# A change to a kernel

A Trainium2 kernel in raw Bass. Each change is traced through the code before it is run; then its result is given, and at the end why.

## The inputs

From the reference program:

~~~python
D_MODEL = 1024
BATCH = 1
SEQ = 1024
DEPTH = 2
GRID_W = 64
CTX_LEN = 256
HEAD_DIM = 64
ROPE_THETA = 10000.0
NORM_EPS = 1e-6
Q_BLOCK = 128
A_HEADS = 4
A_KV_HEADS = 2
B_HEADS = 4
B_QK_DIM = 32
B_V_DIM = 2 * B_QK_DIM
C_HEADS = 8
C_HEAD = 64
C_WIDTH = C_HEADS * C_HEAD
C_DECAY_LORA = 64
C_ICL_LORA = 64
C_GATE_LORA = 128
N_DIR = 2
C_GN_EPS = 64e-5
A_Q = A_HEADS * HEAD_DIM
A_KV = A_KV_HEADS * HEAD_DIM
B_Q = B_HEADS * 2 * B_QK_DIM
B_V = B_HEADS * B_V_DIM
C_SLICE = 3 * C_WIDTH + N_DIR * C_DECAY_LORA + N_DIR * C_ICL_LORA + C_GATE_LORA
IN_SPLITS = (A_Q, A_Q + A_KV, A_Q + 2 * A_KV, A_Q + 2 * A_KV + B_Q, A_Q + 2 * A_KV + 2 * B_Q, A_Q + 2 * A_KV + 2 * B_Q + B_V)
IN_WIDTH = A_Q + 2 * A_KV + 2 * B_Q + B_V + C_SLICE
MIX_WIDTH = A_HEADS * HEAD_DIM + B_HEADS * B_V_DIM + C_WIDTH
N_GROUPS = 4
EXPERTS_PER_GROUP = 8
N_EXPERTS = N_GROUPS * EXPERTS_PER_GROUP
TOP_K = 2
EXPERT_FF = 512
EXPERT_BLOCK = 128
~~~

The reference program's inputs, by name, type and shape:

~~~text
x: float32 [1, 1024, 1024]
c: float32 [1, 1024]
ctx: float32 [1, 256, 1024]
c_ctx: float32 [1024]
w_mod: float32 [2, 1024, 6144]
b_mod: float32 [2, 6144]
g_mix: float32 [2, 1024]
g_ffn: float32 [2, 1024]
w_in: float32 [2, 1024, 3200]
a_q_gain: float32 [2, 64]
a_k_gain: float32 [2, 64]
b_lq1: float32 [2, 32]
b_lk1: float32 [2, 32]
b_lq2: float32 [2, 32]
b_lk2: float32 [2, 32]
b_subln: float32 [2, 64]
c_mu: float32 [2, 1920]
c_w0: float32 [2, 2, 512]
c_w2: float32 [2, 2, 64, 512]
c_a0: float32 [2, 2, 512]
c_a2: float32 [2, 2, 64, 512]
c_g2: float32 [2, 128, 512]
c_k_k: float32 [2, 512]
c_k_a: float32 [2, 512]
c_r_k: float32 [2, 8, 64]
c_ln_w: float32 [2, 512]
c_ln_b: float32 [2, 512]
w_out: float32 [2, 1024, 1024]
r_w_group: float32 [2, 1024, 4]
r_b_group: float32 [2, 4]
r_w_expert: float32 [2, 1024, 32]
r_b_expert: float32 [2, 32]
e_w1: float32 [2, 32, 1024, 512]
e_w3: float32 [2, 32, 1024, 512]
e_w2: float32 [2, 32, 512, 1024]
g_final: float32 [1024]
~~~

## The kernel

This version passes the check below. Parts that the changes do not touch are left out, as marked.

~~~python
from contextlib import ExitStack, contextmanager
import numpy as np
import concourse.bass as bass
from concourse import mybir
F32 = mybir.dt.float32
I32 = mybir.dt.int32
U32 = mybir.dt.uint32
ALU = mybir.AluOpType
ACT = mybir.ActivationFunctionType
AX = mybir.AxisListType
ds = bass.ds
P = 128
D = 1024
DT = D // P
DEPTH = 2
# ... lines 16 to 18 left out
NT = TOK // P
CT = CTX // P
# ... lines 21 to 26 left out
CW = 512
CH = 8
# ... lines 29 to 37 left out
ORDER = [["62", "22", "4", "4", "4", "22", "4", "4", "4", "31", "31", "93", "4", "31", "4", "22", "62", "4", "22",
          "4", "31"],
         ["22", "22", "53", "31", "31", "62", "31", "22", "62", "31", "4", "31", "4", "31", "4", "22", "4", "31"]]
BLOCKS = [sum(-(-sum(int(c, 16) for c in g) // 4) for g in o) for o in ORDER]
# ... lines 42 to 48 left out
OVER = -(-max(most_over(layer) for layer in range(DEPTH)) // TRIO) * TRIO
NB = max(BLOCKS) + OVER
C = 64
NC_CTX = CTX // C
NC_LAT = SEQ // C
# ... lines 54 to 63 left out
def phase(nc):
    sems = []
    with ExitStack() as ctx:
        def sb(name, shape, dt=F32):
            return ctx.enter_context(nc.sbuf_tensor(nc_name(name), shape, dt))
        def sem(name):
            s = nc.alloc_semaphore(nc_name(name))
            sems.append(s)
            return s
# ... lines 73 to 76 left out
def nc_name(name):
    _names[name] = _names.get(name, 0) + 1
    return f"{name}_{_names[name]}"
def rows(ap, start, n=P):
    return ap[ds(start, n), :]
def rope_tables():
    def table(dim):
        half = dim // 2
# ... lines 85 to 93 left out
    cb, sb = table(32)
    return np.concatenate([np.tile(ca, 6), np.tile(cb, 16), np.tile(sa, 6), np.tile(sb, 16)], -1)
ROPE_W = 6 * 64 + 16 * 32
def scan_constants():
    i = np.arange(C)
    before = [i[:, None] < i[None, :], i[:, None] > i[None, :]]
# ... lines 100 to 102 left out
    for z in range(NZ):
# ... lines 104 to 106 left out
        half = np.concatenate([incl, excl], 1)
# ... lines 108 to 120 left out
class Net:
    def __init__(self, nc, ins, out):
        self.ins = ins
# ... lines 124 to 126 left out
        self.mod = nc.dram_tensor("s_mod", [DEPTH, 2, 6 * D], F32).ap()
# ... lines 128 to 131 left out
        self.scan = nc.dram_tensor("s_scan", [TOK, 9 * CW], F32).ap()
        self.gb = nc.dram_tensor("s_gb", [TOK, 2 * CW], F32).ap()
# ... lines 134 to 200 stand in the diff
QK_W = A_Q + A_KV + 2 * B_Q
QB = QK_W // P
V_W = A_KV + B_V
CHUNK = 480
C_CHUNKS = [(n, CHUNK) for n in range(0, CS, CHUNK)]
A_CHUNKS = [(n, min(CHUNK, ATT - n)) for n in range(0, ATT, CHUNK)]
def heads_of(ap, n=CH):
    return ap.rearrange("p (h d) -> p h d", d=HD)
def input_projection_phase(nc, net, ps, layer):
    ins = net.ins
    LAST = 2 * NT
    SHIFTED = ((0, 112), (112, P - 1))
    with phase(nc) as (sb, sem):
        ident = sb("ident", [P, P])
        w = sb("w", [P, len(C_CHUNKS), DT, CHUNK])
        FUSE = layer > 0
# ... lines 217 to 235 left out
        small, st, qst = sb("small", [P, 4]), sb("st", [P, 4, CH]), sb("qst", [P, 2, 3, 6])
        minus_half = sb("minus_half", [P, CH])
# ... lines 238 to 246 left out
        w_in = [sem(f"w_in{c}") for c in range(len(C_CHUNKS))]
        x_in, x_used, sq_done, mean_done, root_done, h_done = (
# ... lines 249 to 254 left out
        w_ps, a_ps, g_ps, w_added, a_added, g_done, sig_done, l_done = (
# ... lines 256 to 286 left out
        with nc.Block() as block:
            @block.sync
            def _(sp):
# ... lines 290 to 296 left out
                def load_mod(j):
                    m = net.mod[layer][j]
                    if FUSE:
                        at = net.mod[layer - 1][j][5 * D:6 * D]
                        sp.dma_start(GA[:], at.partition_broadcast(P)).then_inc(ga_in, 16)
                    sp.dma_start(G[:], m[D:2 * D].partition_broadcast(P)).then_inc(g_in[j], 16)
                    sp.dma_start(S[:], m[0:D].partition_broadcast(P)).then_inc(g_in[j], 16)
# ... lines 304 to 374 left out
                for i in range(-1, LAST + 2):
# ... lines 376 to 403 left out
                    if i == -1:
                        for buf, src in consts:
                            sp.dma_start(buf[:], src).then_inc(c_in, 16)
                        for at, n, name in ((0, 4, "a_q_gain"), (4, 2, "a_k_gain")):
                            rep = bc(name).unsqueeze(1).broadcast_to([P, n, HD])
                            sp.dma_start(gains[:, at:at + n, :], rep).then_inc(gains_in, 16)
# ... lines 410 to 419 left out
            def _(pool):
                def gather(t):
                    if t > 0:
                        pool.wait_ge(x_sum, t)
                    for j, y in enumerate((ya, yb)):
                        pool.indirect_dma_start(y[:], None, net.ye,
                                                bass.IndirectOffsetOnAxis(net.row[:, t, j:j + 1], 0)
                                                ).then_inc(y_in, 16)
                if FUSE:
                    gather(0)
                pool.memset(minus_half[:], -0.5).then_inc(half_set, 1)
                if layer == DEPTH - 1:
                    for b in range(CT):
                        pool.memset(po[b][:, 0:CW], 0.0).then_inc(no_r, 1)
# ... lines 434 to 439 stand in the diff
                        pool.wait_ge(po_done, chunks_before(j + 1 if last else j + 2))
                        pool.wait_ge(prev_in[j % 2], 48 * (j // 2 + 1))
                        for a, b in SHIFTED:
                            pool.dma_start(pf[j % 2][a:b, :], po[j % 3][a + 1:b + 1, :], accum_op=ALU.add
# ... lines 444 to 454 stand in the diff
                        if j > 0:
# ... lines 456 to 461 left out
                    if is_tile(j):
# ... lines 463 to 470 left out
                        pool.tensor_tensor(st[:, 2, :], st[:, 1, :], minus_half[:], ALU.pow).then_inc(kroot_done, 1)
# ... lines 472 to 805 left out
GROUPS = 4
# ... lines 807 to 810 left out
def attention_phase(nc, net, ps, layer):
    ins = net.ins
# ... lines 813 to 816 left out
    with phase(nc) as (sb, sem):
# ... lines 818 to 838 left out
        minus_half = sb("minus_half", [P, 4])
# ... lines 840 to 848 left out
        y_mean, y_root, y_done, stored = sem("y_mean"), sem("y_root"), sem("y_done"), sem("stored")
# ... lines 850 to 897 left out
        with nc.Block() as block:
# ... lines 899 to 911 left out
                    def store(i):
                        sp.wait_ge(y_done, pt.tiles(i) + 1)
                        sp.dma_start(rows(net.y, i * P + pt.r0)[:, 0:512], yo[:]).then_inc(stored, 16)
# ... lines 915 to 1065 left out
            def _(pe):
                pe.wait_ge(ident_in, 16)
                for pt in PARTS:
                    def fill(i, par, n, nth):
# ... lines 1070 to 1078 left out
                        for c, k0 in enumerate(range(0, pt.keys, 512)):
                            w = min(512, pt.keys - k0)
                            if r == 0:
                                at, q, kb = slice(64 * (c % 2), 64 * (c % 2) + 64), g, g // 2
                            else:
                                at, q = slice(32 * c, 32 * c + 32), GROUPS + 2 * g + (r - 1)
# ... lines 1085 to 1088 left out
                    def turn_chunk(i, g, kind, c, bank):
# ... lines 1090 to 1094 left out
                        src = p_b0[g % 2] if kind else p_a
# ... lines 1096 to 1099 left out
                    def weigh(i, g, bank):
                        pe.wait_ge(pT_done, pt.turn(i, g, 1, pt.nc - 1) + 1)
                        for t in range(pt.kt):
                            for kind in range(2):
                                v0 = A_KV + HD * (g % GROUPS) if kind else HD * (g % GROUPS // 2)
                                src = pT_b if kind else pT_a[g % 2]
# ... lines 1106 to 1114 left out
                    def tile(i, par, first, last, nth):
# ... lines 1116 to 1123 left out
                        for g in range(GROUPS + last):
                            def claim(kind, c):
                                place = c if kind else pt.a_place(first, g) + c
# ... lines 1127 to 1160 left out
                            if b_turns:
                                place = 2 * pt.nc if g < GROUPS else pt.nc
# ... lines 1163 to 1175 left out
def scan_phase(nc, net, ps, layer):
    ins = net.ins
    PAIR = 2
    TOP = LEVELS - 1
    PAIRS = (NC_CTX + NC_LAT) // PAIR
# ... lines 1181 to 1187 stand in the diff
        ident = sb("ident", [P, P])
        tri = sb("tri", [P, 2 * P])
# ... lines 1190 to 1197 left out
        e_end = [sb(f"e_end{b}", [P, PAIR, CH]) for b in range(2)]
        vu = [sb(f"vu{b}", [P, PAIR, NZ, CH, C]) for b in range(2)]
        rac = [sb(f"rac{b}", [P, PAIR, CH, P]) for b in range(2)]
        kbc = sb("kbc", [P, PAIR, CH, P])
        G = [sb(f"G{b}", [P, PAIR, NZ, CH, P]) for b in range(2)]
        Ym, T, TT = (sb(n, [P, PAIR, CH, C]) for n in ("Ym", "T", "TT"))
        TT1, Ym1 = sb("TT1", [P, PAIR, CH, C]), sb("Ym1", [P, PAIR, CH, C])
        turned0 = sb("turned0", [P, C])
        inv = [sb(f"inv{b}", [P, PAIR, CH, C]) for b in range(2)]
        X = sb("X", [P, CH, C])
# ... lines 1208 to 1213 stand in the diff
        stored = [sem("stored%d" % j) for j in range(PAIR)]
        c_in, ones_set, cums, ends, exps, end_exp, scaled = (
            sem(n) for n in ("c_in", "ones_set", "cums", "ends", "exps", "end_exp", "scaled"))
        turned, rac_done, kbc_done, g_ps, g_done = (
            sem(n) for n in ("turned", "rac_done", "kbc_done", "g_ps", "g_done"))
        y_ps, ym_done, t_ps, t_done, tt_done, top_done, t1_done = (
            sem(n) for n in ("y_ps", "ym_done", "t_ps", "t_done", "tt_done", "top_done", "t1_done"))
        x_ps, x_done, u_ps, u_done, out_ps, out_done, s_ps, s_done = (
# ... lines 1222 to 1228 stand in the diff
            return (l - 1) * PAIR + j
        def steps(step):
            for i in range(PAIRS + 1):
                step(i, i < PAIRS, i > 0, i % 2)
        def outs_before(p):
            return max(p - SILENT, 0)
        with nc.Block() as block:
            @block.sync
            def _(sp):
# ... lines 1238 to 1241 left out
                for z in range(NZ):
                    sp.dma_start(eye2[half[z]], ins["k_ident"][0:C, 0:C]).then_inc(c_in, 16)
                    sp.dma_start(turned0[half[z]], ins["k_levels"][half[1 - z], 0:C]).then_inc(c_in, 16)
# ... lines 1245 to 1247 left out
                def load(i, lat):
                    for j in range(PAIR):
# ... lines 1250 to 1252 left out
                        for z in range(NZ):
                            src = net.scan[ds(row_of(i, j, z, lat), C), :]
                            for dst, c0 in ((lw[half[z], j, :], SCAN_L + z * CW),
# ... lines 1256 to 1258 left out
                                sp.dma_start(dst, src[:, c0:c0 + CW]).then_inc(in_sem[j], 16)
                def load_v(i, par, lat):
# ... lines 1261 to 1264 left out
                    for j in range(PAIR):
                        for z in range(NZ):
                            src = net.scan[ds(row_of(i, j, z, lat), C), :]
                            sp.dma_start(vu[par][half[1 - z], j, z].rearrange("p h c -> p (h c)"),
                                         src[:, SCAN_V:SCAN_V + CW]).then_inc(v_in[par], 16)
                def store(i, lat):
                    if i < SILENT:
                        return
                    for j in range(PAIR):
                        sp.wait_ge(out_done, outs_before(i) * 2 + (j + 1))
                        for z in range(NZ):
                            sp.dma_start(net.yd[z][ds(row_of(i, j, z, lat), C), :], yo[half[z], j, :]
                                         ).then_inc(stored[j], 16)
                load(0, False)
# ... lines 1279 to 1285 stand in the diff
                             ).then_inc(ahead_in, 16)
                for i in range(1, PAIRS - 1):
                    load(i + 1, i + 1 >= NL)
                    store(i - 1, i - 1 >= NL)
                    load_v(i + 1, (i + 1) % 2, i + 1 >= NL)
                store(PAIRS - 2, True)
                store(PAIRS - 1, True)
                sp.wait_ge(ahead_in, 48)
                for j in range(PAIR):
# ... lines 1295 to 1304 stand in the diff
                        pool.dma_start(net.table[name][:], ins["k_" + name].partition_broadcast(P)).then_inc(k_in, 16)
                    pool.dma_start(net.table["j_row"][:], ins["k_j_row"].partition_broadcast(1)).then_inc(k_in, 16)
                    for l in range(DEPTH):
                        br = net.table["br"][:, l]
                        pool.dma_start(br[:, 0:NG], ins["r_b_group"][l].partition_broadcast(P)).then_inc(k_in, 16)
                        pool.dma_start(br[:, NG:], ins["r_b_expert"][l].partition_broadcast(P)).then_inc(k_in, 16)
                        pool.dma_start(net.table["pos_row"][:, l], ins["k_pos"][l].partition_broadcast(NE)
                                       ).then_inc(k_in, 16)
                        pool.dma_start(net.table["room_row"][:, l], ins["k_room"][l].partition_broadcast(NE)
                                       ).then_inc(k_in, 16)
# ... lines 1315 to 1329 stand in the diff
                def step(i, ahead, behind, par):
                    k = i + 1
                    c0 = (i - 1) * PAIR
                    def exp(j, kind):
                        act.wait_ge(cums, i * 4 + (2 * j + kind + 1))
                        dst = kbt[par] if kind else rat
                        act.activation(by_half(dst, j), ps[:, 2 * kind:2 * kind + 2, :].rearrange(
# ... lines 1337 to 1343 stand in the diff
                        act.activation(rac[par][:, j].rearrange("p h c -> p (h c)"),
# ... lines 1345 to 1348 left out
                    def take_x(j):
                        act.wait_ge(x_ps, c0 + (j + 1))
                        act.activation(X[:], bank(bX), ACT.Copy).then_inc(x_done, 1)
                    def take_u(j):
                        act.wait_ge(u_ps, c0 + (j + 1))
                        for z in range(NZ):
                            act.activation(vu[1 - par][half[z], j, z], bank(bU)[half[z]], ACT.Copy).then_inc(u_done, 1)
                    def take_out(j):
# ... lines 1357 to 1359 left out
                        if outs_before(i - 1) > 0:
                            act.wait_ge(stored[j], outs_before(i - 1) * 32)
                        act.activation(yo[:, j, :], ps[:, bO, :], ACT.Copy).then_inc(out_done, 1)
# ... lines 1363 to 1390 left out
            def _(dve):
# ... lines 1392 to 1397 left out
                def step(i, ahead, behind, par):
# ... lines 1399 to 1434 left out
                    def take_top(j):
                        dve.wait_ge(t_ps, i * (TOP * PAIR) + (at_step(TOP, j) + 1))
                        dve.wait_ge(tt_done, i * ((TOP - 1) * PAIR) + (at_step(TOP - 1, j) + 1))
                        dve.tensor_tensor(inv[par][:, j], bank(2 + j), TT[:, j], ALU.add).then_inc(top_done, 1)
                    def advance(j):
                        dve.wait_ge(end_exp, i)
                        dve.wait_ge(s_ps, c0 + (j + 1))
                        dve.tensor_tensor(state[:, 1 - j], state[:, j], bank(bS), ALU.add)
                        dve.drain()
# ... lines 1444 to 1449 stand in the diff
                        turn(0)
                    if behind:
                        advance(0)
                    if ahead:
# ... lines 1454 to 1472 left out
            def _(pe):
                pe.wait_ge(c_in, 128)
                pe.wait_ge(ones_set, 2)
                def step(i, ahead, behind, par):
# ... lines 1477 to 1480 left out
                    def cum(j):
# ... lines 1482 to 1484 left out
                        elif i > 0:
                            pe.wait_ge(top_done, i * PAIR)
                        for kind in range(2):
                            for z in range(NZ):
                                mm = pe.matmul(ps[:, 2 * kind + 1 - z, :], tri[half[z], kind * P:kind * P + P],
                                               lw[half[z], j, :], start=True, stop=True)
                            mm.then_inc(cums, 1)
                    def end():
# ... lines 1493 to 1499 stand in the diff
                    def turn(j):
                        for kind, src in enumerate((rat, kbt[par])):
# ... lines 1502 to 1506 left out
                            for h in range(CH):
# ... lines 1508 to 1550 left out
                    def read_x(j):
                        if j == 0:
                            pe.wait_ge(v_in[1 - par], (i + 1) // 2 * 64)
                            pe.wait_ge(end_exp, i)
# ... lines 1555 to 1566 left out
                    def solve(j):
                        pe.wait_ge(x_done, c0 + (j + 1))
                        if j == 0:
                            pe.wait_ge(top_done, i * PAIR)
                        for h in range(CH):
                            for z in range(NZ):
                                mm = pe.matmul(bank(bU)[half[z], h, :], inv[1 - par][half[z], j, h, :],
                                               X[half[z], h, :], start=True, stop=True)
# ... lines 1575 to 1580 stand in the diff
                                               kbt[1 - par][:, j, h, 1 - z, :],
                                               vu[1 - par][:, j, z, h, :], start=True, stop=True)
                        mm.then_inc(s_ps, 1)
                    def read_out(j):
# ... lines 1585 to 1588 left out
                        for h in range(CH):
                            for z in range(NZ):
                                o = half[1 - z]
                                pe.matmul(bank(bO)[half[z], h, :], rac[1 - par][o, j, h, 0:C], state[o, j, h, :],
                                          start=(h == 0), stop=False, skip_group_check=True)
                        for h in range(CH):
                            for z in range(NZ):
                                mm = pe.matmul(bank(bO)[half[z], h, :], G[1 - par][:, j, z, h, 0:C],
# ... lines 1597 to 1602 stand in the diff
                        read_x(0)
                    if ahead:
# ... lines 1605 to 1607 left out
                    if ahead:
# ... lines 1609 to 1612 left out
                    if ahead:
# ... lines 1614 to 1619 stand in the diff
                        solve(1)
                    if ahead:
# ... lines 1622 to 1625 left out
                        read_out(1)
# ... lines 1627 to 1634 stand in the diff
    T0 = CT if layer == DEPTH - 1 else 0
# ... lines 1636 to 1644 stand in the diff
        lnw, lnb = sb("lnw", [P, CW]), sb("lnb", [P, CW])
# ... lines 1646 to 1650 left out
        x, f = [sb(f"x{b}", [P, D]) for b in range(2)], [sb(f"f{b}", [P, D]) for b in range(2)]
# ... lines 1652 to 1662 stand in the diff
        y_read, y_mid, y_sq, y_var, y_root, y_done = (
# ... lines 1664 to 1667 left out
        YB, FB = 0, 6
        PB = lambda t: 2 + 2 * (t % 2)
# ... lines 1670 to 1672 left out
        with nc.Block() as block:
            @block.sync
            def _(sp):
# ... lines 1676 to 1687 left out
                def load_x(t):
                    b = t % 2
                    seg, at = ("ctx", T0 + t) if cond(t) else ("lat", T0 + t - CT)
                    if t > 1:
                        sp.wait_ge(f_done, t - 1)
                        sp.wait_ge(x_stored[b], 16 * (t // 2))
# ... lines 1694 to 1699 stand in the diff
                    load_y(t)
# ... lines 1701 to 1703 left out
            def _(pool):
                bc = lambda ap: ap.partition_broadcast(P)
                pool.dma_start(lnw[:], bc(ins["c_ln_w"][layer])).then_inc(ln_in, 16)
                pool.dma_start(lnb[:], bc(ins["c_ln_b"][layer])).then_inc(ln_in, 16)
                for j in reversed(range(conds)):
                    pool.dma_start(GA[:, j, :], bc(net.mod[layer][j][2 * D:3 * D])).then_inc(mod_in, 16)
                pool.dma_start(gain[:], bc(ins["g_ffn"][layer])).then_inc(mod_in, 16)
# ... lines 1711 to 1741 stand in the diff
                    act.wait_ge(y_mid, t + 1)
# ... lines 1743 to 1746 left out
                def turn_y(t):
                    act.wait_ge(y_ps, t + 1)
                    act.activation(yT[:], ps[:, YB:YB + 2, :].rearrange("p b (t n) -> p (b t) n", n=P), ACT.Copy
                                   ).then_inc(yT_done, 1)
                def square_x(t):
                    act.wait_ge(x_done, t + 1)
                    act.activation(xg[:], x[t % 2][:], ACT.Square, accum_out=small[:, 0:1]).then_inc(x_sq, 1)
                    act.dma_start(rows(net.x, row0(t)), x[t % 2][:]).then_inc(x_stored[t % 2], 16)
                def root_f(t):
                    act.wait_ge(f_var, t + 1)
                    act.activation(small[:, 2:3], small[:, 1:2], ACT.Sqrt).then_inc(f_root, 1)
# ... lines 1758 to 1780 left out
            def _(dve):
# ... lines 1782 to 1843 left out
                    dve.sem_inc(y_done, 1)
# ... lines 1845 to 1855 stand in the diff
                    if 0 <= t - 1 < n:
# ... lines 1857 to 1863 left out
                    if t == 0:
# ... lines 1865 to 1872 stand in the diff
                        norm_y(t + 2)
# ... lines 1874 to 1877 left out
            def _(pe):
                def turn_y(t):
# ... lines 1880 to 1884 left out
                                          ident[:])
# ... lines 1886 to 1904 stand in the diff
                    tr.then_inc(f_ps, 1)
                def route(t):
                    pe.wait_ge(fT_done, t + 1)
# ... lines 1908 to 1920 stand in the diff
                    if t < n:
# ... lines 1922 to 1924 left out
                    if t + 1 < n:
# ... lines 1926 to 1933 stand in the diff
    blocks, ranks, first_unit = [], [], {}
    for group in ORDER[layer]:
        at, spans = 4 * len(blocks), []
        for c in group:
            r = next(i for i, u in left if u == int(c, 16))
            left.remove((r, int(c, 16)))
            spans.append((len(ranks), at, at + int(c, 16)))
            first_unit[r] = at
# ... lines 1942 to 1955 left out
def expert_phase(nc, net, ps, layer):
    ins = net.ins
# ... lines 1958 to 1966 left out
    with phase(nc) as (sb, sem):
        ident, before, before_e, rev, e_row, m_row, j_row, iota, token, e_col = (
            net.table[s] for s in ("ident", "before", "before_e", "rev", "e_row", "m_row", "j_row", "iota", "token",
                                   "e_col"))
# ... lines 1971 to 2013 left out
        stored = [sem(f"stored{b}") for b in range(2)]
# ... lines 2015 to 2018 left out
        XB, UP, DN, TH = 0, 2, 4, 6
# ... lines 2020 to 2027 left out
        with nc.Block() as block:
            @block.sync
            def _(sp):
# ... lines 2031 to 2035 left out
                def load(w, name, e, done):
                    src = ins[name][layer].rearrange("e (p t) f -> e p (t f)", p=P)[ds(e, 1)]
# ... lines 2038 to 2109 left out
                def store(k, row0, b, free, experts, done):
                    act.wait_ge(down, k + 1)
                    if experts:
                        act.sem_inc(free, experts)
                    act.activation(yo[b][:], ps[:, DN:DN + 2, :], ACT.Copy).then_inc(y_done, 1)
                    act.wait_ge(y_done, k + 1)
                    act.dma_start(rows(net.ye, row0), yo[b][:]).then_inc(done, 16)
# ... lines 2117 to 2403 left out
def combine_phase(nc, net, ps, layer):
    ins = net.ins
# ... lines 2406 to 2408 left out
    AHEAD, XB = 4, 3
# ... lines 2410 to 2417 left out
        small = [sb(f"small{b}", [P, 4]) for b in range(2)]
        y_in = [sem(f"y_in{b}") for b in range(AHEAD)]
        x_in, stored = ([sem(f"{s}{b}") for b in range(XB)] for s in ("x_in", "stored"))
        c_in, y_read, summed, sq_done, var_done, root_done, o_done = (
            sem(s) for s in ("c_in", "y_read", "summed", "sq_done", "var_done", "root_done", "o_done"))
# ... lines 2423 to 2448 left out
                def store(t):
                    act.wait_ge(o_done if last else summed, t + 1)
                    dst = rows(net.out[0], t * P) if last else rows(net.x, row0(t))
                    act.dma_start(dst, result(t)[:]).then_inc(stored[t % XB], 16)
# ... lines 2453 to 2524 left out
def build(nc, ins, out):
    net = Net(nc, ins, out)
    with (nc.psum_tensor("ps", [P, 8, 512], F32) as ps_t, nc.sbuf_tensor("logits", [P, NT, NG + NE], F32) as logits,
          nc.sbuf_tensor("gate", [P, NT, 2], F32) as gate, nc.sbuf_tensor("row", [P, NT, 2], U32) as row,
          nc.sbuf_tensor("blocks", [1, OVER + 1 + NE], I32) as blocks, nc.sbuf_tensor("act", [P, DT, 2], F32) as act):
        ps = ps_t[:]
        net.act = act
        net.logits, net.gate, net.row, net.blocks = logits, gate, row, blocks
# ... lines 2533 to 2538 left out
    for layer in range(DEPTH):
# ... lines 2540 to 2544 left out
def kernel(**inputs):
# ... lines 2546 to 2548 left out
    arrays, ins = {}, {}
    for name, a in {**{n: inputs[n] for n in INPUTS}, **constants()}.items():
        a = np.ascontiguousarray(a)
        arrays[f"in_{name}"] = a
        ins[name] = nc.dram_tensor(f"in_{name}", a.shape, mybir.dt.from_np(a.dtype), kind="ExternalInput").ap()
# ... lines 2554 to 2556 left out
~~~

## The check

Each version is built for the chip and then run in the instruction-level simulator with its race detector on. The run must end, and the outputs must be finite and agree with the reference within bounds. A version can fail by a data race, a semaphore race, a deadlock, NaN or inf, wrong values, a read of memory that it has not written, or a refusal by the build. The simulator fills memory that was never written with NaN and refuses most reads of bytes that still belong to an earlier tile. The race detector takes semaphore waits and drains, with what follows from them, as order. Queue order serves between TensorE's matmuls and transposes, except in the row-tile case below; on another engine it does not order a compute instruction's write after an earlier compute instruction's read, whatever the distance. It also counts as data races, when nothing orders them, two engines on one PSUM bank and 32-partition quadrant, reads included; two matmuls from different row tiles of one tiling mode into one bank and quadrant; and two Pool instructions in which different Q7 cores both read or both write the same 16 partitions, the cores being counted from each operand's start partition. A wait on an engine's compute instruction covers its earlier compute instructions. Most reads of SBUF or PSUM bytes last written under another tensor's name are refused, padding included.

## Change 1, to the kernel above

~~~diff
--- before.py
+++ after.py
@@ -134,67 +134,66 @@
         self.yd = nc.dram_tensor("s_yd", [NZ, TOK, CW], F32).ap()
         self.f = nc.dram_tensor("s_f", [TOK, D], F32).ap()
         self.ye = nc.dram_tensor("s_ye", [NB * P, D], F32).ap()
+MOD_N, MOD_C = 512, 4
+THIRD = MOD_N * MOD_C
+THIRDS = [(0, 1), (0, 2), (1, 0), (1, 1), (1, 2)]
+def strip(c):
+    return slice(32 * c, 32 * c + 2)
 def modulation_phase(nc, net, ps):
-    NW = 512
-    NCH = 6 * D // NW
-    QC = 4
-    NBK = NCH // QC
-    WB = 4
     ins = net.ins
     with phase(nc) as (sb, sem):
         cond = sb("cond", [P, 2, DT])
         sig = sb("sig", [P, 2, DT])
         act = net.act
-        wt = [sb(f"wt{b}", [P, 6 * D]) for b in range(WB)]
-        bias = sb("bias", [P, NBK, NW])
-        res = sb("res", [P, NBK, NW])
-        cond_in, sig_done, act_done, b_in = sem("cond_in"), sem("sig_done"), sem("act_done"), sem("b_in")
-        w_in = [sem(f"w_in{b}") for b in range(WB)]
-        w_used, added, stored = (sem(n) for n in ("w_used", "added", "stored"))
-        chunk = lambda t, c: t[32 * (c % QC):32 * (c % QC) + 2, c // QC, :]
-        def store(eng, first):
-            for c in range(first, NCH, 2):
-                eng.wait_ge(added, c + 1)
-                eng.dma_start(net.mod[0][:, c * NW:(c + 1) * NW], chunk(res, c)).then_inc(stored, 16)
+        wt = [sb(f"wt{n}", [P, THIRD]) for n in range(DT)]
+        bias = sb("bias", [P, MOD_N])
+        res = sb("res", [P, MOD_N])
+        cond_in, sig_done, act_done, b_clear, b_in = (
+            sem(n) for n in ("cond_in", "sig_done", "act_done", "b_clear", "b_in"))
+        w_in = [sem(f"w_in{n}") for n in range(DT)]
+        summed, added, stored = (sem(n) for n in ("summed", "added", "stored"))
         with nc.Block() as block:
             @block.sync
             def _(sp):
                 sp.dma_start(cond[:, 0, :], ins["c"].rearrange("o (p t) -> p (o t)", t=DT)).then_inc(cond_in, 16)
                 sp.dma_start(cond[:, 1, :], ins["c_ctx"].rearrange("(p t) -> p t", t=DT)).then_inc(cond_in, 16)
                 for n in range(DT):
-                    if n >= WB:
-                        sp.wait_ge(w_used, n - WB + 1)
-                    src = ins["w_mod"][0].rearrange("(p t) n -> p t n", t=DT)[:, n, :]
-                    sp.dma_start(wt[n % WB][:], src).then_inc(w_in[n % WB], 16)
-                store(sp, 0)
+                    src = ins["w_mod"][0].rearrange("(p t) n -> p t n", t=DT)[:, n, 0:THIRD]
+                    sp.dma_start(wt[n][:], src).then_inc(w_in[n], 16)
+                sp.wait_ge(added, 1)
+                for c in range(0, MOD_C, 2):
+                    sp.dma_start(net.mod[0][:, c * MOD_N:(c + 1) * MOD_N], res[strip(c), :]).then_inc(stored, 16)
+                sp.wait_ge(stored, MOD_C * 16)
             @block.scalar
             def _(act_e):
                 act_e.wait_ge(cond_in, 32)
                 act_e.activation(sig[:], cond[:], ACT.Sigmoid).then_inc(sig_done, 1)
-                for c in range(NCH):
-                    src = ins["b_mod"][0][c * NW:(c + 1) * NW].partition_broadcast(2)
-                    act_e.dma_start(chunk(bias, c), src).then_inc(b_in, 16)
-                store(act_e, 1)
-                act_e.wait_ge(stored, NCH * 16)
+                act_e.wait_ge(b_clear, 1)
+                for c in range(MOD_C):
+                    src = ins["b_mod"][0][c * MOD_N:(c + 1) * MOD_N].partition_broadcast(2)
+                    act_e.dma_start(bias[strip(c), :], src).then_inc(b_in, 16)
+                act_e.wait_ge(added, 1)
+                for c in range(1, MOD_C, 2):
+                    act_e.dma_start(net.mod[0][:, c * MOD_N:(c + 1) * MOD_N], res[strip(c), :]).then_inc(stored, 16)
             @block.vector
             def _(dve):
+                dve.memset(bias[:], 0.0).then_inc(b_clear, 1)
+                dve.memset(ps[:, 0, :], 0.0).then_inc(b_clear, 1)
                 dve.wait_ge(sig_done, 1)
                 dve.tensor_tensor(act[:].rearrange("p t j -> p j t"), cond[:], sig[:], ALU.mult).then_inc(act_done, 1)
-                dve.wait_ge(b_in, NCH * 16)
-                dve.wait_ge(w_used, DT)
-                for c in range(NCH):
-                    q = slice(32 * (c % QC), 32 * (c % QC) + 2)
-                    dve.tensor_tensor(chunk(res, c), ps[q, c // QC, :], chunk(bias, c), ALU.add).then_inc(added, 1)
+                dve.wait_ge(b_in, MOD_C * 16)
+                dve.wait_ge(summed, 1)
+                dve.tensor_tensor(res[:], ps[:, 0, :], bias[:], ALU.add).then_inc(added, 1)
             @block.tensor
             def _(pe):
                 pe.wait_ge(act_done, 1)
+                pe.wait_ge(b_clear, 2)
                 for n in range(DT):
-                    pe.wait_ge(w_in[n % WB], (n // WB + 1) * 16)
-                    for c in range(NCH):
-                        q = slice(32 * (c % QC), 32 * (c % QC) + 2)
-                        mm = pe.matmul(ps[q, c // QC, :], act[:, n, :], wt[n % WB][:, c * NW:(c + 1) * NW],
+                    pe.wait_ge(w_in[n], 16)
+                    for c in range(MOD_C):
+                        mm = pe.matmul(ps[strip(c), 0, :], act[:, n, :], wt[n][:, c * MOD_N:(c + 1) * MOD_N],
                                        start=(n == 0), stop=(n == DT - 1))
-                    mm.then_inc(w_used, 1)
+                mm.then_inc(summed, 1)
 FIRST = {"ctx": 0, "lat": CT}
 SCAN_R, SCAN_V, SCAN_A, SCAN_B, SCAN_K, SCAN_L = 0, CW, 2 * CW, 3 * CW, 5 * CW, 7 * CW
 DECAY = float(np.exp(np.float32(-0.5)))
@@ -434,6 +433,11 @@
                     pool.wait_ge(no_r, CT)
                 pool.wait_ge(half_set, 1)
                 def step(i):
+                    if FUSE and i + 2 < NT:
+                        gather(i + 2)
+                    if i + 1 < NT:
+                        pool.wait_ge(mean_done, i + 2)
+                        pool.tensor_tensor(small[:, 3:4], small[:, 1:2], minus_half[:, 0:1], ALU.pow).then_inc(root_done, 1)
                     j = i - 2
                     if is_tile(j):
                         last = j in (CT - 1, NT - 1)
@@ -444,11 +448,6 @@
                                            ).then_inc(next_in, 16)
                         after = ins["k_zero"] if last else po[(j + 1) % 3][0:1, :]
                         pool.dma_start(pf[j % 2][P - 1:P, :], after, accum_op=ALU.add).then_inc(next_in, 16)
-                    if FUSE and i + 2 < NT:
-                        gather(i + 2)
-                    if i + 1 < NT:
-                        pool.wait_ge(mean_done, i + 2)
-                        pool.tensor_tensor(small[:, 3:4], small[:, 1:2], minus_half[:, 0:1], ALU.pow).then_inc(root_done, 1)
                     j = i - 3
                     if is_tile(j):
                         pool.wait_ge(kd_done, j + 1)
@@ -1181,7 +1180,11 @@
     NL = NC_CTX // PAIR
     SILENT = NL if layer == DEPTH - 1 else 0
     net.ahead = ExitStack()
-    net.w_out = net.ahead.enter_context(nc.sbuf_tensor(nc_name("w_out"), [P, DT, D], F32))
+    MODULATES = layer < DEPTH - 1
+    OWN = DT // 2 if MODULATES else DT
+    FILLERS = len(THIRDS) * DT if MODULATES else 0
+    PER_STEP = FILLERS // PAIRS
+    net.w_out = net.ahead.enter_context(nc.sbuf_tensor(nc_name("w_out"), [P, OWN, D], F32))
     net.w_route = net.ahead.enter_context(nc.sbuf_tensor(nc_name("w_route"), [P, DT, NG + NE], F32))
     with phase(nc) as (sb, sem):
         ahead_in = sem("ahead_in")
@@ -1208,6 +1211,12 @@
         state = sb("state", [P, 2, CH, C])
         yo = sb("yo", [P, PAIR, CW])
         zero = sb("zero", [P, CW])
+        if MODULATES:
+            w_mod = [sb(f"w_mod{b}", [P, THIRD]) for b in range(2)]
+            bias, res = sb("bias", [P, MOD_N]), sb("res", [P, MOD_N])
+        w_mod_in = [sem(f"w_mod_in{b}") for b in range(2)]
+        bias_clear, bias_in, w_mod_used, mod_added, mod_stored = (
+            sem(s) for s in ("bias_clear", "bias_in", "w_mod_used", "mod_added", "mod_stored"))
         zero_set, ye_clear, k_in = sem("zero_set"), sem("ye_clear"), sem("k_in")
         in_sem = [sem("in_sem%d" % j) for j in range(PAIR)]
         v_in = [sem("v_in%d" % b) for b in range(2)]
@@ -1222,7 +1231,10 @@
             sem(n) for n in ("x_ps", "x_done", "u_ps", "u_done", "out_ps", "out_done", "s_ps", "s_done"))
         half = (slice(0, C), slice(C, P))
         bank = lambda b: ps[:, b, :].rearrange("p (h c) -> p h c", c=C)
-        bX, bU, bS, bO = 4, 5, 6, 7
+        bX = bU = 4
+        bM = 5
+        bS = bE = 6
+        bO = 7
         by_half = lambda t, j: t[:, j].rearrange("p h z d -> p z h d")
         by_head = lambda t, j: t[:, j].rearrange("p z (h d) -> p z h d", d=HD)
         def at_step(l, j):
@@ -1279,7 +1291,8 @@
                 load_v(0, 0, False)
                 load(1, False)
                 load_v(1, 1, False)
-                sp.dma_start(net.w_out[:], ins["w_out"][layer].rearrange("(t p) n -> p t n", p=P)).then_inc(ahead_in, 16)
+                sp.dma_start(net.w_out[:], ins["w_out"][layer].rearrange("(t p) n -> p t n", p=P)[:, 0:OWN, :]
+                             ).then_inc(ahead_in, 16)
                 sp.dma_start(net.w_route[:, :, 0:NG], ins["r_w_group"][layer].rearrange("(t p) n -> p t n", p=P)
                              ).then_inc(ahead_in, 16)
                 sp.dma_start(net.w_route[:, :, NG:], ins["r_w_expert"][layer].rearrange("(t p) n -> p t n", p=P)
@@ -1295,10 +1308,37 @@
                     sp.wait_ge(stored[j], 32 * outs_before(PAIRS))
             @block.gpsimd
             def _(pool):
+                def load_mod(n):
+                    l, third = THIRDS[n // DT]
+                    if n >= 2:
+                        pool.wait_ge(w_mod_used, n - 1)
+                    src = ins["w_mod"][l].rearrange("(p t) n -> p t n", t=DT)[:, n % DT, third * THIRD:(third + 1) * THIRD]
+                    pool.dma_start(w_mod[n % 2][:], src).then_inc(w_mod_in[n % 2], 16)
+                def load_bias(g):
+                    l, third = THIRDS[g]
+                    if g > 0:
+                        pool.wait_ge(mod_added, g)
+                    for c in range(MOD_C):
+                        at = third * THIRD + c * MOD_N
+                        pool.dma_start(bias[strip(c), :], ins["b_mod"][l][at:at + MOD_N].partition_broadcast(2)
+                                       ).then_inc(bias_in, 16)
+                def store_mod(g):
+                    l, third = THIRDS[g]
+                    pool.wait_ge(mod_added, g + 1)
+                    for c in range(MOD_C):
+                        at = third * THIRD + c * MOD_N
+                        pool.dma_start(net.mod[l][:, at:at + MOD_N], res[strip(c), :]).then_inc(mod_stored, 16)
                 pool.memset(ones[:], 1.0).then_inc(ones_set, 1)
                 pool.memset(state[:, 0], 0.0).then_inc(ones_set, 1)
+                if MODULATES:
+                    load_mod(0)
+                    load_mod(1)
+                    pool.memset(bias[:], 0.0).then_inc(bias_clear, 1)
+                    pool.wait_ge(bias_clear, 1)
+                    load_bias(0)
                 if layer == 0:
-                    pool.wait_ge(top_done, PAIR)
+                    load_mod(2)
+                    load_mod(3)
                     for name in ("ident", "before", "before_e", "token", "e_col"):
                         pool.dma_start(net.table[name][:], ins["k_" + name]).then_inc(k_in, 16)
                     for name in ("rev", "e_row", "m_row", "iota"):
@@ -1315,15 +1355,22 @@
                     pool.wait_ge(k_in, 16 * (10 + 4 * DEPTH))
                     pool.memset(zero[:], 0.0).then_inc(zero_set, 1)
                     pool.wait_ge(zero_set, 1)
-                    pieces = 0
-                    for b in range(min(BLOCKS), NB):
-                        if (b - min(BLOCKS)) % 3 == 0:
-                            pool.wait_ge(top_done, min(PAIRS, (b - min(BLOCKS)) // 3 + 1) * PAIR)
-                        for c in range(D // CW):
+                    pieces = [(b, c) for b in range(min(BLOCKS), NB) for c in range(D // CW)]
+                    cleared = 0
+                    for n in range(4, FILLERS):
+                        load_mod(n)
+                        while cleared * (FILLERS - 4) < len(pieces) * (n - 3):
+                            b, c = pieces[cleared]
                             pool.dma_start(net.ye[b * P:(b + 1) * P, c * CW:(c + 1) * CW], zero[:]
                                            ).then_inc(ye_clear, 16)
-                            pieces += 1
-                    pool.wait_ge(ye_clear, 16 * pieces)
+                            cleared += 1
+                        if n % DT == 1:
+                            g = n // DT - 1
+                            store_mod(g)
+                            load_bias(g + 1)
+                    store_mod(len(THIRDS) - 1)
+                    pool.wait_ge(mod_stored, 16 * MOD_C * len(THIRDS))
+                    pool.wait_ge(ye_clear, 16 * cleared)
             @block.scalar
             def _(act):
                 act.wait_ge(c_in, 128)
@@ -1337,7 +1384,7 @@
                             "p z (h d) -> p z h d", d=HD), ACT.Exp).then_inc(exps, 1)
                     def end():
                         act.wait_ge(ends, k)
-                        act.activation(e_end[par][:].rearrange("p j h -> p (j h)"), ps[:, bX, 0:PAIR * CH], ACT.Exp
+                        act.activation(e_end[par][:].rearrange("p j h -> p (j h)"), ps[:, bE, 0:PAIR * CH], ACT.Exp
                                        ).then_inc(end_exp, 1)
                     def turn(j):
                         act.wait_ge(turned, i * 4 + (2 * j + 1))
@@ -1444,6 +1491,14 @@
                         dve.tensor_tensor(state[:, 1 - j], state[:, 1 - j],
                                           e_end[1 - par][:, j].unsqueeze(2).broadcast_to([P, CH, C]), ALU.mult
                                           ).then_inc(s_done, 1)
+                    def add_bias(g):
+                        dve.wait_ge(bias_in, 16 * MOD_C * (g + 1))
+                        if g > 0:
+                            dve.wait_ge(mod_stored, 16 * MOD_C * g)
+                        dve.wait_ge(w_mod_used, DT * (g + 1))
+                        dve.tensor_tensor(res[:], ps[:, bM, :], bias[:], ALU.add).then_inc(mod_added, 1)
+                    if i > 0 and PER_STEP and i * PER_STEP % DT == 0:
+                        add_bias(i * PER_STEP // DT - 1)
                     if ahead:
                         scale(0)
                         scale(1)
@@ -1493,7 +1548,7 @@
                         for j in range(PAIR):
                             for h in range(CH):
                                 for z in range(NZ):
-                                    mm = pe.matmul(ps[half[1 - z], bX, j * CH + h:j * CH + h + 1],
+                                    mm = pe.matmul(ps[half[1 - z], bE, j * CH + h:j * CH + h + 1],
                                                    lw[half[z], j, h * HD:(h + 1) * HD], ones[half[z], :],
                                                    start=True, stop=True)
                         mm.then_inc(ends, 1)
@@ -1575,6 +1630,8 @@
                         mm.then_inc(u_ps, 1)
                     def update(j):
                         pe.wait_ge(u_done, (c0 + (j + 1)) * 2)
+                        if j == 1 and ahead:
+                            pe.wait_ge(end_exp, k)
                         for h in range(CH):
                             for z in range(NZ):
                                 mm = pe.matmul(bank(bS)[half[1 - z], h, :],
@@ -1597,6 +1654,18 @@
                                                vu[1 - par][:, j, z, h, :], start=False, stop=True,
                                                skip_group_check=True)
                         mm.then_inc(out_ps, 1)
+                    def modulate(place):
+                        if not (ahead and place < PER_STEP):
+                            return
+                        n = i * PER_STEP + place
+                        q = n % DT
+                        pe.wait_ge(w_mod_in[n % 2], 16 * (n // 2 + 1))
+                        if q == 0 and n > 0:
+                            pe.wait_ge(mod_added, n // DT)
+                        for c in range(MOD_C):
+                            mm = pe.matmul(ps[strip(c), bM, :], net.act[:, q, :], w_mod[n % 2][:, c * MOD_N:(c + 1) * MOD_N],
+                                           start=(q == 0), stop=(q == DT - 1))
+                        mm.then_inc(w_mod_used, 1)
                     if ahead:
                         cum(0)
                     if behind:
@@ -1614,6 +1683,7 @@
                         turn(1)
                     if behind:
                         read_x(1)
+                    modulate(0)
                     if ahead:
                         gram(0)
                     if behind:
@@ -1627,8 +1697,11 @@
                     for l in range(1, LEVELS if ahead else 0):
                         for j in range(PAIR):
                             up(l, j)
+                        if l in (2, 4):
+                            modulate(l // 2)
                         for j in range(PAIR):
                             grow(l, j)
+                    modulate(3)
                 steps(step)
 def mix_output_phase(nc, net, ps, layer):
     ins = net.ins
@@ -1636,9 +1709,7 @@
     n = NT - T0
     RW = NG + NE
     conds = 2 if T0 < CT else 1
-    NW, QC = 512, 4
-    GROUP_AT = [2, 5, 8] if layer < DEPTH - 1 else []
-    strip = lambda c: slice(32 * c, 32 * c + 2)
+    OWN = net.w_out.shape[1]
     with phase(nc) as (sb, sem):
         ident = sb("ident", [P, P])
         w, wr = net.w_out, net.w_route
@@ -1652,11 +1723,10 @@
         ysq, xg, fs = sb("ysq", [P, CW]), sb("xg", [P, D]), sb("fs", [P, D])
         yT, fT = sb("yT", [P, DT, P]), sb("fT", [P, DT, P])
         st, small = sb("st", [P, 5, CH]), sb("small", [P, 4])
-        if GROUP_AT:
-            w_mod = sb("w_mod", [P, DT, QC * NW])
-            bias, res = sb("bias", [P, len(GROUP_AT), NW]), sb("res", [P, len(GROUP_AT), NW])
-        bias_clear, bias_in, w_mod_in, mod_ps, mod_added, mod_stored = (
-            sem(s) for s in ("bias_clear", "bias_in", "w_mod_in", "mod_ps", "mod_added", "mod_stored"))
+        if OWN < DT:
+            w_rest = sb("w_rest", [P, DT - OWN, D])
+        w_rows = lambda q: w[:, q] if q < OWN else w_rest[:, q - OWN]
+        rest_in = sem("rest_in")
         ident_in, ln_in, mod_in = sem("ident_in"), sem("ln_in"), sem("mod_in")
         yd_in, gb_in, ya_in, x_in = ([sem(f"{s}{b}") for b in range(2)] for s in ("yd_in", "gb_in", "ya_in", "x_in"))
         x_stored, f_stored = ([sem(f"{s}{b}") for b in range(2)] for s in ("x_stored", "f_stored"))
@@ -1694,6 +1764,9 @@
                     sp.dma_start(x[b][:], stream_rows(net, layer, seg, at)).then_inc(x_in[b], 16)
                 load_y(0)
                 sp.dma_start(ident[:], ins["k_ident"]).then_inc(ident_in, 16)
+                if OWN < DT:
+                    src = ins["w_out"][layer].rearrange("(t p) n -> p t n", p=P)
+                    sp.dma_start(w_rest[:], src[:, OWN:, :]).then_inc(rest_in, 16)
                 load_y(1)
                 load_x(0)
                 for t in range(2, n):
@@ -1711,31 +1784,6 @@
                 for j in reversed(range(conds)):
                     pool.dma_start(G[:, j, :], bc(net.mod[layer][j][4 * D:5 * D])).then_inc(mod_in, 16)
                     pool.dma_start(S[:, j, :], bc(net.mod[layer][j][3 * D:4 * D])).then_inc(mod_in, 16)
-                def load_group(g):
-                    cols = slice(g * QC * NW, (g + 1) * QC * NW)
-                    src = ins["w_mod"][layer + 1].rearrange("(p t) n -> p t n", t=DT)[:, :, cols]
-                    pool.dma_start(w_mod[:], src).then_inc(w_mod_in, 16)
-                def store_group(g):
-                    for c in range(QC):
-                        at = (g * QC + c) * NW
-                        pool.dma_start(net.mod[layer + 1][:, at:at + NW], res[strip(c), g, :]).then_inc(mod_stored, 16)
-                if GROUP_AT:
-                    load_group(0)
-                    pool.memset(bias[:], 0.0).then_inc(bias_clear, 1)
-                    pool.wait_ge(bias_clear, 1)
-                    for g in range(len(GROUP_AT)):
-                        for c in range(QC):
-                            at = (g * QC + c) * NW
-                            src = ins["b_mod"][layer + 1][at:at + NW].partition_broadcast(2)
-                            pool.dma_start(bias[strip(c), g, :], src).then_inc(bias_in, 16)
-                for g in range(1, len(GROUP_AT)):
-                    pool.wait_ge(mod_ps, g)
-                    load_group(g)
-                for g in range(len(GROUP_AT)):
-                    pool.wait_ge(mod_added, g + 1)
-                    store_group(g)
-                if GROUP_AT:
-                    pool.wait_ge(mod_stored, 16 * QC * len(GROUP_AT))
             @block.scalar
             def _(act):
                 def square_y(t):
@@ -1845,11 +1893,6 @@
                 def keep_logits(t):
                     dve.wait_ge(lg_ps, t + 1)
                     dve.tensor_copy(net.logits[:, T0 + t, :], ps[:, FB, 0:RW]).then_inc(lg_used, 1)
-                def add_bias(g):
-                    if g == 0:
-                        dve.wait_ge(bias_in, 16 * QC * len(GROUP_AT))
-                    dve.wait_ge(mod_ps, g + 1)
-                    dve.tensor_tensor(res[:, g, :], ps[:, FB + 1, :], bias[:, g, :], ALU.add).then_inc(mod_added, 1)
                 for t in range(-2, n + 2):
                     if 0 <= t - 2 < n:
                         keep_logits(t - 2)
@@ -1865,8 +1908,6 @@
                         for j in range(conds):
                             dve.scalar_tensor_tensor(G[:, j, :], G[:, j, :], 1.0, gain[:], ALU.add, ALU.mult)
                         dve.drain()
-                    if t - 1 in GROUP_AT:
-                        add_bias(GROUP_AT.index(t - 1))
                     if 0 <= t - 1 < n:
                         norm_x(t - 1)
                     if t + 2 < n:
@@ -1886,19 +1927,19 @@
                     tr.then_inc(y_ps, 1)
                 def product(t):
                     pe.wait_ge(yT_done, t + 1)
+                    if t == 0 and OWN < DT:
+                        pe.wait_ge(rest_in, 16)
                     if t > 1:
                         pe.wait_ge(prod_used, t - 1)
                     for c in range(2):
                         for q in range(DT):
-                            mm = pe.matmul(ps[:, PB(t) + c, :], yT[:, q, :], w[:, q, c * 512:(c + 1) * 512],
+                            mm = pe.matmul(ps[:, PB(t) + c, :], yT[:, q, :], w_rows(q)[:, c * 512:(c + 1) * 512],
                                            start=(q == 0), stop=(q == DT - 1))
                     mm.then_inc(prod, 1)
                 def turn_f(t):
                     pe.wait_ge(f_done, t + 1)
                     if t > 0:
                         pe.wait_ge(lg_used, t)
-                    if t in GROUP_AT:
-                        pe.wait_ge(mod_added, GROUP_AT.index(t) + 1)
                     for q in range(DT):
                         tr = pe.transpose(ps[:, FB + q // 4, (q % 4) * P:(q % 4 + 1) * P],
                                           f[t % 2][:, q * P:(q + 1) * P], ident[:])
@@ -1908,13 +1949,6 @@
                     for q in range(DT):
                         mm = pe.matmul(ps[:, FB, 0:RW], fT[:, q, :], wr[:, q, :], start=(q == 0), stop=(q == DT - 1))
                     mm.then_inc(lg_ps, 1)
-                def modulate(g):
-                    pe.wait_ge(w_mod_in, 16 * (g + 1))
-                    for q in range(DT):
-                        for c in range(QC):
-                            mm = pe.matmul(ps[strip(c), FB + 1, :], net.act[:, q, :], w_mod[:, q, c * NW:(c + 1) * NW],
-                                           start=(q == 0), stop=(q == DT - 1))
-                    mm.then_inc(mod_ps, 1)
                 pe.wait_ge(ident_in, 16)
                 turn_y(0)
                 for t in range(n + 1):
@@ -1926,8 +1960,6 @@
                         turn_y(t + 1)
                     if t > 0:
                         route(t - 1)
-                    if t in GROUP_AT:
-                        modulate(GROUP_AT.index(t))
     net.ahead.close()
 def expert_plan(layer):
     left = list(enumerate(ROOM[layer]))
~~~

### Trace

1. Hunks in order.
- Modulation phase: only columns 0:2048 of `net.mod[0]`; eight `wt` tiles, one PSUM bank (0), new `b_clear` and `summed`.
- Input projection, Pool: `gather(i + 2)` and the `small` pow move ahead of the `j = i - 2` shifts.
- Scan allocations: `w_out` is `[P, OWN, D]`; new `w_mod`, `bias`, `res` and five semaphores. Banks: `bX = bU = 4`, `bM = 5`, `bS = bE = 6`.
- Scan SP loads half of `w_out`. Pool gains `load_mod`, `load_bias`, `store_mod`; ye clears are repaced and the `top_done` waits go.
- ACT and PE `end` use `bE`; DVE gains `add_bias`; PE gains the `update` wait and `modulate`.
- Mix: modulation removed; `w_rest`, `w_rows` and `rest_in` added.

2. Modulation phase. DVE does `memset(bias)` (b_clear 1) and `memset(ps[:, 0, :])` (b_clear 2). ACT waits 1 before its four bias DMAs, and PE waits 2 before matmuls. The increments come from one engine in order. DVE's full read `ps[:, 0, :] + bias` needs its own memsets finished: `b_in` 64 follows ACT's wait on b_clear 1, and `summed` follows PE's wait on b_clear 2. Both orders go through semaphores, so the DVE read-after-write hazard in the Trainium skill (VectorE: DVE Perf Modes) does not arise.
Matmul n=0 has `start`, in four separate quadrants, with groups n=0..7 each. The inner `c` runs to 3 and `summed` rides the very last matmul. SP and ACT each store two strips after `added`; SP waits `stored` 64, the full sum. Eight `wt` tiles take 64 KiB, against 96 KiB before.

3. Who reads `net.mod[0]` beyond 2048? Input projection in layer 0 reads `m[D:2D]` and `m[0:D]`: columns 0..2047, written. The `5*D:6*D` read belongs to FUSE, layer 1. Mix reads 2D..5D after the scan. `THIRDS` covers (0,1), (0,2) and all of layer 1. Nothing printed reads early.

4. Pool reordering. Could waiting `mean_done` i+2 before the shifts for tile i-2 block them? It does if DVE or ACT needs `next_in` of tile i-2 before producing that mean. Those engines' lines (472 to 805) are left out, so this stays open. For a race on `small[:, 3:4]`: trips i=0 and 1 already reach the pow with no shift section before it. Its protection therefore cannot have come from the moved section in those trips.

5. Counts in the scan. TOK is 1280, so PAIRS = (4+16)/2 = 10, FILLERS = 40, PER_STEP = 4. PE emits places 0, 1, 2, 3 for i=0..9: n=0..39, given levels reaching 4 (the number is not printed, but C=64 has six doublings). Layer 1 has PER_STEP 0, so `modulate` returns and `add_bias` is skipped.

6. Weight buffers. n=0 waits `w_mod_in[0]` 16; n=20 waits 176 on buffer 0; n=39 waits 320 on buffer 1. `load_mod(n)` waits `w_mod_used` n-1, that is, matmul set n-2 finished, the last reader of that buffer. The next increment of each `w_mod_in` follows that use, so counts do not mix. Layer 0 loads 0, 1, 2, 3 and then 4..39, all forty.

7. Bias and result. DVE at i=2 runs `add_bias(0)`: bias_in 64, w_mod_used 8. PE finished n=7 at the end of step 1, without DVE's step 2. PE n=8 waits mod_added 1, before overwriting bank 5. Pool at n=9 waits used 8, then mod_added 1, stores four strips and reloads bias. At i=4 DVE waits bias_in 128 and mod_stored 64 before rewriting `res`. The last is i=10: `add_bias(4)` with used 40; `steps` runs i up to 10. Pool then waits mod_stored 320. Does a cycle exist at n=8? DVE needs used 8 and bias, PE needs DVE, and Pool's load of 8 needs used 7: none.
The Pool bias memset is followed by `wait_ge(bias_clear, 1)` before the DMAs, so DVE's read of all rows is ordered through bias_in.

8. Clears: at n=39, `cleared*36 < len*36` runs to `len(pieces)`. The removed `top_done` waits touched neither zero nor table memory; they were pacing. `zero_set` and `k_in` waits remain.

9. Bank 4 shared by X and U. `solve(j)` waits `x_done`, so ACT's read of X precedes U, and the row-tile change is separated by that wait. Next, `read_x(j+1)` overwrites U: its state comes from `advance(j)`, behind `s_ps`, behind `update(j)`, which waits both `u_done`. The `s_done` wait in `read_x` lies in lines 1555 to 1566, left out, but the state operand requires it.

10. Bank 6 shared by S and E. `end()` contains no wait (line 1493 is its loop). In the old bank 4 it had to avoid ACT's X reads, while on PE only `read_x(0)` waits `end_exp` i; so its call sits after `solve(1)`, in the omitted 1622 to 1625. There `advance(0)` has read bank 6, since `read_x(1)` needed its state. Then `update(1)` waits `end_exp` k. In the next step `update(0)` follows `read_x(0)`'s `end_exp` i, and the next `end` follows `advance(1)` likewise.
Could the new wait hang? It does if `end()` is issued after `update(1)`, or if ACT's `end` stands behind `take_out(1)`. Both orders are in omitted lines; an ahead block does stand between `solve(1)` and `read_out(1)`.

11. Unwritten PSUM. `add_bias` reads all 128 partitions of bank 5, while `modulate` writes only two rows per quadrant. The scan itself no longer writes the rest. Input projection chunks are 480 wide, but attention uses 512-wide key chunks and transposes. Whether they covered bank 5 fully lies in omitted lines; one tensor name `ps` serves everywhere. The extra rows never leave `res`.

12. Legality: Pool touches only SBUF and DMA; `add_bias` has one PSUM input; matmul outputs are 512 fp32, one bank, at partitions 0/32/64/96. Space in layer 0: +20480 B for `w_mod`, `bias`, `res`, −16384 B for `w_out`, net +4096 B per partition; the total cannot be formed from the printed lines.

13. Mix. `w_rows(q)` gives q 0..3 from `w_out` and q 4..7 from `w_rest`, loaded from `src[:, OWN:, :]` and guarded by `rest_in` 16 before product 0. Layer 1 has OWN 8 and makes no `w_rest`. Removed `mod_added` waits go with removed writers of bank FB+1. The route and turn waits on `lg_used` remain.

14. Weighing. No printed line yields a fault. The riskiest new access is the bank 6 sharing, closed by `pe.wait_ge(end_exp, k)` in `update(1)` and the kept `end_exp` i wait. Remaining risks are the full-bank read of bank 5, the order of ACT's `end`, and space. The forecast is a pass.

Verdict before the run: it passes the check (chance of passing: 71 in 100).

### Result

The version passed the check. It also gave the right result on a Trainium2 chip.

## Why change 1 passed

A near version read memory that it had not written, or went out of bounds:

~~~text
RuntimeError: Attempt to read data for psum tensor ps (id: 1) accessed memory that's partially uninitialized
~~~

From that version to this one:

~~~diff
--- before.py
+++ after.py
@@ -179,4 +179,5 @@
             def _(dve):
                 dve.memset(bias[:], 0.0).then_inc(b_clear, 1)
+                dve.memset(ps[:, 0, :], 0.0).then_inc(b_clear, 1)
                 dve.wait_ge(sig_done, 1)
                 dve.tensor_tensor(act[:].rearrange("p t j -> p j t"), cond[:], sig[:], ALU.mult).then_inc(act_done, 1)
@@ -187,4 +188,5 @@
             def _(pe):
                 pe.wait_ge(act_done, 1)
+                pe.wait_ge(b_clear, 2)
                 for n in range(DT):
                     pe.wait_ge(w_in[n], 16)
@@ -1336,5 +1338,6 @@
                     load_bias(0)
                 if layer == 0:
-                    pool.wait_ge(top_done, PAIR)
+                    load_mod(2)
+                    load_mod(3)
                     for name in ("ident", "before", "before_e", "token", "e_col"):
                         pool.dma_start(net.table[name][:], ins["k_" + name]).then_inc(k_in, 16)
@@ -1355,7 +1358,7 @@
                     pieces = [(b, c) for b in range(min(BLOCKS), NB) for c in range(D // CW)]
                     cleared = 0
-                    for n in range(2, FILLERS):
+                    for n in range(4, FILLERS):
                         load_mod(n)
-                        while cleared * (FILLERS - 2) < len(pieces) * (n - 1):
+                        while cleared * (FILLERS - 4) < len(pieces) * (n - 3):
                             b, c = pieces[cleared]
                             pool.dma_start(net.ye[b * P:(b + 1) * P, c * CW:(c + 1) * CW], zero[:]
~~~

The easiest place to break is `modulation_phase`. Its add now reads all 128 partitions: `dve.tensor_tensor(res[:], ps[:, 0, :], bias[:], ALU.add)`. The matmuls write only `ps[strip(c), 0, :]`, two rows in each of four quadrants, so 8 rows; the other 120 have no printed writer before this phase.

`dve.memset(ps[:, 0, :], 0.0)` writes them. `pe.wait_ge(b_clear, 2)` puts the memset before the first matmul, and `dve.wait_ge(summed, 1)` carries that order to the add. The matmuls with `start=(n == 0)` then overwrite the eight useful rows, so the zeros do not enter the sums.

The near version lacks this memset and this wait; its other differences, Pool's `top_done` wait, the place of `load_mod(2)` and `load_mod(3)` and the pacing of the clears, touch no PSUM. Its message, a read of `ps` that is "partially uninitialized", fits a bank with 8 written rows and 120 unwritten; the add is the likely reader, since the message does not name the instruction. `bias` needs its own memset for the same reason. The deciding rule comes from the check and the message: every byte that a VectorE add reads must have been written, even where only the strips are stored afterwards.

The trace in hindsight. The forecast was right. Step 2 decided it by ordering both memsets before the matmuls and the add, but it never said that the bank memset supplies 120 rows; only step 11 raised unwritten PSUM, for bank 5. Step 14 ranked the bank 6 sharing as riskiest, while the near failure concerned the full-bank read.

Step 1 is false in "`res` and five semaphores": five single ones plus two in `w_mod_in` make seven. The other numbers recount correctly. Step 13 is false in "The route and turn waits on `lg_used` remain": only `turn_f` waits on `lg_used`; `route` waits on `fT_done` alone, before and after the change.

Steps 4, 5, 9, 10 and 11 rested partly on left-out lines; step 10 guessed where `end()` is called. The pass settles the doubts about `mean_done`, the number of levels, a hang through `end_exp`, bank 5 coverage and space.

To carry over. When strip-wise reads of a PSUM bank are merged into one full-partition read, count the rows the matmuls write and find the ordered writer of every other row, in each phase where the merge is made.
